# A change to a kernel

A Trainium2 kernel in Tile. Each change is traced through the code before it is run; then its result is given, and at the end why.

## The inputs

From the reference program:

~~~python
D_MODEL = 1024
BATCH = 1
SEQ = 128
DEPTH = 2
DEC_BATCH = 1
DEC_SEQ = 256
PAST_LEN = 128
GRID_W = 64
HEAD_DIM = 64
BRANCH_W = D_MODEL // 2
GLA_HEADS = 4
GLA_DV = BRANCH_W // GLA_HEADS
GLA_DK = GLA_DV // 2
GLA_LOWRANK = 16
GLA_TAU = 16.0
GLA_CHUNK = 32
SWA_Q_HEADS = BRANCH_W // HEAD_DIM
SWA_KV_HEADS = 2
SWA_GROUP = SWA_Q_HEADS // SWA_KV_HEADS
SWA_WINDOW = 128
SWA_BLOCK = 128
NA_HEADS = BRANCH_W // HEAD_DIM
NA_ROWS = 8
NA_COLS = 16
MLP_HIDDEN = 4 * D_MODEL
ROPE_BASE = 10000.0
EPS = 1e-6
Q_BLOCK = 128
SPLIT_SIZES = (
    GLA_HEADS * GLA_DK, GLA_HEADS * GLA_DK, GLA_HEADS * GLA_DV, GLA_HEADS * GLA_DV,
    GLA_LOWRANK, GLA_LOWRANK,
    SWA_Q_HEADS * HEAD_DIM, SWA_KV_HEADS * HEAD_DIM, SWA_KV_HEADS * HEAD_DIM,
    NA_HEADS * HEAD_DIM, NA_HEADS * HEAD_DIM, NA_HEADS * HEAD_DIM,
    D_MODEL, D_MODEL, D_MODEL,
)
IN_W = sum(SPLIT_SIZES)
kernel_name = "hybrid_prefix_diffusion_trunk_step"
~~~

The reference program's inputs, by name, type and shape:

~~~text
x_prompt: float32 [1, 128, 1024]
x_sample: float32 [1, 256, 1024]
state_gla: float32 [1, 2, 2, 4, 64, 128]
cache_swa_k: float32 [1, 2, 128, 2, 64]
cache_swa_v: float32 [1, 2, 128, 2, 64]
cache_na_k: float32 [1, 2, 128, 8, 64]
cache_na_v: float32 [1, 2, 128, 8, 64]
c: float32 [1, 1024]
c_ctx: float32 [1024]
w_mod: float32 [2, 1024, 6144]
b_mod: float32 [2, 6144]
norm1: float32 [2, 1024]
norm2: float32 [2, 1024]
w_in: float32 [2, 1024, 6944]
w_a2_f: float32 [2, 16, 256]
b_a_f: float32 [2, 256]
w_a2_b: float32 [2, 16, 256]
b_a_b: float32 [2, 256]
gla_onorm: float32 [2, 128]
qn_swa: float32 [2, 64]
kn_swa: float32 [2, 64]
sink_swa: float32 [2, 8]
qn_na: float32 [2, 64]
kn_na: float32 [2, 64]
rpb_na: float32 [2, 8, 15, 31]
w_pa: float32 [2, 512, 1024]
w_pb: float32 [2, 512, 1024]
w_pc: float32 [2, 512, 1024]
w_o: float32 [2, 1024, 1024]
w_fc1: float32 [2, 1024, 4096]
w_fc2: float32 [2, 4096, 1024]
~~~

## The kernel

This version passes the check below. Parts that the changes do not touch are left out, as marked.

~~~python
from contextlib import ExitStack
import numpy as np
import concourse.bass as bass
import concourse.tile as tile
from concourse import mybir
from concourse._compat import with_exitstack
F32 = mybir.dt.float32
F32R = mybir.dt.float32r
U8 = mybir.dt.uint8
I32 = mybir.dt.int32
AF = mybir.ActivationFunctionType
ALU = mybir.AluOpType
AX = mybir.AxisListType
D = 1024
KT = 8
T = 384
DEPTH = 2
HID = 4096
EPS = 1e-6
BIG = 1.0e30
LEVELS = (64, 32, 16, 8, 4, 2, 1)
OFF = dict(aq=0, ak=256, av=512, ar=1024, al=1536, bq=1568, bk=2080, bv=2208, cq=2336, ck=2848, cv=3360)
GOFF = dict(a=3872, b=4896, c=5920)
CONDS = ((0, slice(0, 128)), (1, slice(128, 384)))
_PAR = [("c", 16)]
# ... lines 26 to 28 left out
PAR = {}
# ... lines 30 to 33 left out
NPAR = _o
@with_exitstack
def trunk_kernel(ctx: ExitStack, tc: tile.TileContext, A: dict):
    nc = tc.nc
    PSUM = bass.MemoryType.PSUM
    pers = ctx.enter_context(tc.tile_pool(name="pers", bufs=1))
    wpool = ctx.enter_context(tc.tile_pool(name="wpool", bufs=3))
    small = ctx.enter_context(tc.tile_pool(name="small", bufs=4))
    npool = ctx.enter_context(tc.tile_pool(name="npool", bufs=1))
    pmm = ctx.enter_context(tc.tile_pool(name="pmm", bufs=4, space=PSUM))
    pbx = ctx.enter_context(tc.tile_pool(name="pbx", bufs=3, space=PSUM))
    pmd = ctx.enter_context(tc.tile_pool(name="pmd", bufs=1, space=PSUM))
    dram = ctx.enter_context(tc.tile_pool(name="dram", bufs=1, space=bass.MemoryType.DRAM))
    def act(out, in_, func=AF.Copy, **kw):
        nc.scalar.activation(out=out, in_=in_, func=func, **kw)
    def tt(out, a, b, op):
        nc.vector.tensor_tensor(out=out, in0=a, in1=b, op=op)
    def stt(out, a, s, b, op0, op1):
        nc.vector.scalar_tensor_tensor(out=out, in0=a, scalar=s, in1=b, op0=op0, op1=op1)
    def ts(out, a, s1, op0, s2=None, op1=None):
        if op1 is None:
            nc.vector.tensor_scalar(out, a, s1, None, op0=op0)
        else:
            nc.vector.tensor_scalar(out, a, s1, s2, op0=op0, op1=op1)
    def mm(out, lhsT, rhs, start=True, stop=True):
        nc.tensor.matmul(out, lhsT, rhs, start=start, stop=stop)
    def mid(ap, n):
        p, m = ap.shape
        return ap.rearrange("p (o m) -> p o m", o=1).to_broadcast([p, n, m])
    def last(ap, n):
        p, m = ap.shape
        return ap.rearrange("p (m o) -> p m o", o=1).to_broadcast([p, m, n])
    def load(name, shape, dt=F32):
        t = pers.tile(shape, dt, name=name)
        nc.sync.dma_start(out=t, in_=A[name])
        return t
    par = load("par", [128, NPAR])
    ident = load("ident", [128, 128])
    def P(n):
        return par[:, PAR[n]]
    xt = {}
    def alloc_x(ct):
        return pers.tile([128, T], F32, tag=f"x{ct}", name=f"x{ct}")
    xdram = dram.tile([D, T], F32, name="xdram")
    def load_x(ct, src):
        xt[ct] = alloc_x(ct)
        nc.sync.dma_start(out=xt[ct], in_=src[ct * 128:(ct + 1) * 128, :])
    for ct in range(KT):
        load_x(ct, A["x"])
    ones = pers.tile([128, 256], F32, name="ones")
    nc.vector.memset(ones, 1.0)
    sT = pers.tile([128, KT, 32], F32, name="sT")
    nc.gpsimd.memset(sT, 0.0)
    th = small.tile([128, 16], F32, tag="s16", name="th")
# ... lines 88 to 90 left out
    consts = {}
    def late_consts():
        consts["swam"] = load("swam", [128, 2, T])
        for name, shape in (("lvl", [128, len(LEVELS) * 128]), ("colok", [128, 64])):
            r = wpool.tile([128, 1024], F32, tag="raw", name="mraw", bufs=NRAW)[:, :shape[1]]
            nc.sync.dma_start(out=r, in_=A[name])
            consts[name] = pers.tile(shape, U8, name=name)
# ... lines 98 to 101 left out
        for i in range(2):
            t_ = pers.tile([128, 640], F32, name=f"tb{i}")
# ... lines 104 to 106 left out
    def rstd(ss, n, inv):
        xe = small.tile([128, 16], F32, tag="rx", name="rx")[:, :n]
        y = small.tile([128, 16], F32, tag="ry", name="ry")[:, :n]
        t = small.tile([128, 16], F32, tag="rt", name="rt")[:, :n]
        ts(xe, ss, inv, ALU.mult, EPS, ALU.add)
        ts(y.bitcast(I32), xe.bitcast(I32), -0.5, ALU.mult, 1597463007.0, ALU.add)
        ts(xe, xe, -0.5, ALU.mult)
        for _ in range(3):
            tt(t, y, y, ALU.mult)
            tt(t, t, xe, ALU.mult)
            stt(y, t, 1.5, y, ALU.add, ALU.mult)
        return y
    class Unit:
        alloc = None
        pre = None
        def __init__(self, srcs, comp, split=True, needs=()):
            self.srcs, self.comp, self.split, self.needs = srcs, comp, split, needs
        def load(self):
            if self.alloc:
                self.raw = self.alloc()
            else:
                self.raw = wpool.tile([128, 1024], F32, tag="raw", name="raw", bufs=NRAW)
            for dst, src in self.srcs:
                nc.sync.dma_start(out=dst(self.raw), in_=src)
        def cut(self):
            if not self.split:
                return
            self.hi = wpool.tile([128, 1024], F32R, tag="whi", name="whi", bufs=NHI)
            self.lo = wpool.tile([128, 1024], F32R, tag="wlo", name="wlo", bufs=NHI)
            n = self.n
            act(self.hi[:, :n], self.raw[:, :n])
            tt(self.lo[:, :n], self.raw[:, :n], self.hi[:, :n], ALU.subtract)
    units = []
    def add_unit(srcs, comp, n=1024, split=True, needs=()):
        u = Unit(srcs, comp, split, needs)
        u.n = n
        units.append(u)
    modcol = [pers.tile([128, 48, 2], F32, name=f"modcol{l}") for l in range(DEPTH)]
    a1 = [pers.tile([128, KT, 2], F32, name=f"a1_{l}") for l in range(DEPTH)]
    a2 = [pers.tile([128, KT, 2], F32, name=f"a2_{l}") for l in range(DEPTH)]
    g1 = [pers.tile([128, KT, 2], F32, name=f"g1_{l}") for l in range(DEPTH)]
    mdst = {}
    def mod_cols(l, acc, n, pt, dst, bias):
        for i in range(n):
            nc.tensor.transpose(pt[:, i, :], acc[:, i * 128:(i + 1) * 128], ident)
        v = pt.rearrange("p n (j r) -> p n r j", j=4)[:, :, 0:2, :]
        nc.vector.tensor_reduce(out=dst, in_=v, axis=AX.X, op=ALU.add)
        tt(dst, dst, last(bias, 2), ALU.add)
    def mod_units(l, cc, acc_alloc, raw_alloc=None):
        w = A["w_mod"][l].rearrange("(k p) n -> p k n", p=128)
        out = []
        for u in range(4):
            def comp(un, u=u):
                if u == 0:
                    mdst["ps"] = pmd.tile([128, 512], F32, tag="md", name="md")
# ... lines 162 to 166 left out
                if u == 3:
                    acc = acc_alloc()
                    act(acc, ps)
                    pc = pbx.tile([128, 4, 128], F32, tag="bx", name="pc")
# ... lines 171 to 183 left out
    def mod_first(kt, raws, acc_alloc):
        w = A["w_mod"][0].rearrange("(k p) n -> p k n", p=128)
        class U:
            needs, n, pre = (), 0, None
            def load(self):
                self.raw = []
                for s_ in range(2):
                    r = raws(s_)
                    nc.sync.dma_start(out=r, in_=w[:, :, s_ * D + kt * 128:s_ * D + kt * 128 + 128])
                    self.raw.append(r)
            def cut(self):
                pass
            def comp(self, _):
                ps = pmd.tile([128, 4, 128], F32, tag="md", name="md")
                for s_ in range(2):
                    for k in range(KT):
                        j = k % 4
                        mm(ps[32 * j:32 * j + 32, s_, :], sT[:, k, :], self.raw[s_][:, k, :], k < 4, k >= 4)
                acc = acc_alloc()[:, 0:256]
                act(acc, ps[:, 0:2, :].rearrange("p s n -> p (s n)"))
                m = modcol[0][:, 0:16, :].rearrange("p (s k) c -> p k s c", s=2)[:, kt]
                mod_cols(0, acc, 2, ps[:, 2:4, :], m, P("bm0")[:, 0:16].rearrange("p (s k) -> p k s", s=2)[:, kt])
                stt(a1[0][:, kt, :], m[:, 1, :], 1.0, P("n10")[:, kt:kt + 1].to_broadcast([128, 2]), ALU.add, ALU.mult)
        return U()
    nst = {}
    def norm_acc(ct):
        sq = npool.tile([128, T], F32, tag="nsq", name="nsq", bufs=2)
        act(sq, xt[ct], AF.Square)
        if ct == 0:
            nst["acc"] = npool.tile([128, T], F32, tag="nacc", name="nacc", bufs=1)
# ... lines 214 to 216 left out
        if ct < KT - 2:
            return
        src = nst["acc"] if ct == KT - 2 else sq
        ps = pbx.tile([128, 4], F32, tag="bx", name="nss")
        for t in range(3):
            mm(ps[:, t:t + 1], src[:, t * 128:(t + 1) * 128], ones[:, 0:1])
        if ct == KT - 2:
            nst["ss"] = small.tile([128, 4], F32, tag="nss", name="nsum", bufs=1)
            ts(nst["ss"][:, 0:3], ps[:, 0:3], 1.0 / D, ALU.mult, EPS, ALU.add)
        else:
            nst["ps"] = ps
    hs = {}
    def norm_head():
        n = small.tile([128, 16], F32, tag="nch", name="nch", bufs=1)
# ... lines 231 to 234 left out
        for _ in range(3):
            for c in range(3):
                c1 = slice(c, c + 1)
                stt(t[:, c1], y[:, c1], xh[:, c1], y[:, c1], ALU.mult, ALU.mult)
            stt(y, t, 1.5, y, ALU.add, ALU.mult)
        pr = pbx.tile([128, T], F32, tag="bx", name="nrs")
        for c in range(3):
            mm(pr[:, c * 128:(c + 1) * 128], y[:, c:c + 1].to_broadcast([128, 128]), ident)
        rs = npool.tile([128, T], F32, tag="nacc", name="nrb", bufs=1)
        act(rs, pr)
        nst["pr"], nst["rs"] = pr, rs
        hs["hh"] = pers.tile([128, KT, T], F32R, tag="hh", name="hh")
        hs["hl"] = pers.tile([128, KT, T], F32R, tag="hl", name="hl")
    def norm_kt(kt, sc, sh, halloc):
        hh, hl = hs["hh"][:, kt, :], hs["hl"][:, kt, :]
        u = npool.tile([128, T], F32, tag="nsq", name="nu", bufs=2)
        tt(u, xt[kt], nst["pr"] if kt == 0 else nst["rs"], ALU.mult)
        h = halloc()
        for c, s_ in CONDS:
            act(hh[:, s_], u[:, s_], AF.Identity, scale=sc[:, kt, c:c + 1], bias=sh[:, kt, c:c + 1])
            ts(h[:, s_], u[:, s_], sc[:, kt, c:c + 1], ALU.mult, sh[:, kt, c:c + 1], ALU.add)
        tt(hl, h, hh, ALU.subtract)
    tasks = []
    done = set()
    def spawn(name, gen):
        tasks.append((name, gen))
    def step(width=2):
        for name, gen in tasks[:width]:
            try:
                with tc.high_priority(offset=HP):
                    next(gen)
            except StopIteration:
                tasks.remove((name, gen))
                done.add(name)
    def drain(names):
        n = 0
        while not all(x in done for x in names):
            step()
            n += 1
            assert n < 100000
    def run(us, rate, la_load=4, la_cut=2):
        n = len(us)
        for i in range(-la_load, n):
            if i + la_load < n:
                us[i + la_load].load()
            if 0 <= i + la_cut < n and i + la_cut >= 0:
                us[i + la_cut].cut()
            if i >= 0:
                u = us[i]
                if u.needs:
                    drain(u.needs)
                if u.pre:
                    u.pre()
                u.comp(u)
                for _ in range(rate(i) if callable(rate) else rate):
                    step()
    def feat_units(w, c0, nk, xin, evac, first_needs=(), nc_=2):
        out = []
        stt_ = {}
        kk = 8 // nc_
        nu = nk // kk
        wid = 128 * nc_
        for u in range(nu):
            def comp(un, u=u):
                hh, hl = xin()
                for c in range(nc_):
                    if u == 0:
                        stt_[c] = pmm.tile([128, T], F32, tag="mm", name="mmf")
                    ps = stt_[c]
                    for i in range(kk):
                        kt = kk * u + i
                        a = i * wid + c * 128
                        wh, wl = un.hi[:, a:a + 128], un.lo[:, a:a + 128]
                        mm(ps, wh, hh(kt), kt == 0, False)
                        mm(ps, wh, hl(kt), False, False)
                        mm(ps, wl, hh(kt), False, kt == nk - 1)
                    if u == nu - 1:
                        evac(c, ps)
            src = w[u * kk * 128:(u + 1) * kk * 128, c0:c0 + wid].rearrange("(k p) n -> p k n", p=128)
            un = Unit([(lambda r: r.rearrange("p (k n) -> p k n", k=kk), src)], comp,
                      needs=first_needs if u == 0 else ())
            un.n = 1024
            out.append(un)
        return out
    def tok_units(l, pieces, evac):
# ... lines 320 to 323 left out
        for u in range(4):
            def comp(un, u=u):
                for t in range(3):
                    if u == 0:
                        stt_[t] = pmm.tile([128, 512], F32, tag="mm", name="mmt")
# ... lines 329 to 349 left out
    def h_in():
        hh, hl = hs["hh"], hs["hl"]
        return (lambda k: hh[:, k, :]), (lambda k: hl[:, k, :])
    def x_update(l, ct, ps, gate):
        for c, s in CONDS:
            stt(xt[ct][:, s], ps[:, s], gate[:, ct, c:c + 1], xt[ct][:, s], ALU.mult, ALU.add)
    def mixer(l, mp):
        M = {}
        us = []
        def mt(shape, tag, bufs, name, dt=F32):
            return mp.tile(shape, dt, tag=tag, name=name, bufs=bufs)
        def t2(name, n=512):
            return mt([128, 512], "t2", 4, name)[:, :n]
        def t3(name):
            return mt([128, 770], "t3", 6, name)
        def w25(name):
            return mt([128, 640], "w25", 4, name)
        def bx(shape, name):
            return pbx.tile(shape, F32, tag="bx", name=name)
# ... lines 369 to 382 left out
        def new_oT(m):
            M["oTh" + m] = mt([128, 4, T], "oTh", 2, "oTh", F32R)
            M["oTl" + m] = mt([128, 4, T], "oTl", 2, "oTl", F32R)
        def prep():
            kctx = t2("kctx", 128)
            nc.sync.dma_start(out=kctx, in_=A["cache_swa_k"][0, l].rearrange("t h d -> t (h d)"))
            nc.sync.dma_start(out=M["vB"][:, 3, :], in_=A["cache_swa_v"][0, l].rearrange("t h d -> t (h d)"))
            kc2 = t2("kc2")
            nc.sync.dma_start(out=kc2, in_=A["cache_na_k"][0, l].rearrange("t h d -> t (h d)"))
            nc.sync.dma_start(out=M["vC"][:, 3, :], in_=A["cache_na_v"][0, l].rearrange("t h d -> t (h d)"))
            rope = consts["rope"]
            tq = M["tq"]
            ts(M["gq"], P(f"qs{l}"), 0.125, ALU.mult)
            ts(M["gc"], P(f"qc{l}"), 0.125, ALU.mult)
            ts(M["on"], P(f"on{l}"), 0.5, ALU.mult)
            for i, (g, s) in enumerate(((P(f"qs{l}"), 0.125), (P(f"ks{l}"), 1.0))):
                gv = g.rearrange("p (a h e) -> p a h e", a=2, h=2)
                for t in range(2):
                    stt(tq[:, 2 * i, t, :], rope[:, 0, t, :], s, g, ALU.mult, ALU.mult)
                    sv = rope[:, 1, t, :].rearrange("p (a h e) -> p a h e", a=2, h=2)
                    ov = tq[:, 2 * i + 1, t, :].rearrange("p (a h e) -> p a h e", a=2, h=2)
                    for h in range(2):
                        stt(ov[:, :, h, :], sv[:, :, h, :], s, gv[:, :, 1 - h, :], ALU.mult, ALU.mult)
            yield
            ps = bx([128, 128], "pk")
            nc.tensor.transpose(ps, kctx, ident)
            act(M["kTB"][:, 384:512], ps)
            ps = bx([128, 4, 128], "pk")
            for j in range(4):
                nc.tensor.transpose(ps[:, j, :], kc2[:, j * 128:(j + 1) * 128], ident)
            act(M["kTC"][:, :, 128:256], ps)
            nc.vector.tensor_copy(M["kTC"][:, :, 512:640], M["kTC"][:, :, 128:256])
            yield
        def b_norm(t):
            a = qk[t]
            sq = t3("sq")[:, :640]
            act(sq, a, AF.Square)
            ss = small.tile([128, 16], F32, tag="ss", name="ss")
            nc.vector.tensor_reduce(out=ss[:, 0:10], in_=sq.rearrange("p (h d) -> p h d", d=64), axis=AX.X, op=ALU.add)
            yield
            y = rstd(ss[:, 0:10], 10, 1.0 / 64)
            a3 = a.rearrange("p (h d) -> p h d", d=64)
            tt(a3, a3, last(y, 64), ALU.mult)
            yield
            if t == 0:
                o = t3("bo")[:, :640]
                tt(o[:, :512].rearrange("p (j t d) -> p t j d", j=4, t=2), a[:, :512].rearrange("p (t j d) -> p t j d", t=2, j=4),
                   M["gq"].rearrange("p (o q d) -> p o q d", o=1, q=1).to_broadcast([128, 2, 4, 64]), ALU.mult)
                tt(o[:, 512:].rearrange("p (h d) -> p h d", d=64), a3[:, 8:10, :], mid(P(f"ks{l}"), 2), ALU.mult)
                nc.gpsimd.dma_start(out=A["o_swa_k"][l], in_=o[:, 512:])
                a = o
            else:
                o1, o2 = t3("o1")[:, :640], t3("o2")[:, :640]
                for i, (c0, nh) in enumerate(((0, 8), (512, 2))):
                    av = a[:, c0:c0 + nh * 64]
                    tC, tS = M["tq"][:, 2 * i, t - 1, :], M["tq"][:, 2 * i + 1, t - 1, :]
                    tt(o1[:, c0:c0 + nh * 64].rearrange("p (h d) -> p h d", d=64), av.rearrange("p (h d) -> p h d", d=64),
                       mid(tC, nh), ALU.mult)
                    a5 = av.rearrange("p (n a h e) -> p n a h e", a=2, h=2, e=16)
                    o5 = o2[:, c0:c0 + nh * 64].rearrange("p (n a h e) -> p n a h e", a=2, h=2, e=16)
                    s4 = tS.rearrange("p (o a h e) -> p o a h e", o=1, a=2, h=2)
                    for h in range(2):
                        tt(o5[:, :, :, h, :], a5[:, :, :, 1 - h, :], s4[:, :, :, h, :].to_broadcast([128, nh, 2, 16]), ALU.mult)
                v = "p (t j d) -> p t j d"
                tt(a[:, :512].rearrange("p (j t d) -> p t j d", j=4, t=2), o1[:, :512].rearrange(v, t=2, j=4),
                   o2[:, :512].rearrange(v, t=2, j=4), ALU.add)
                tt(a[:, 512:], o1[:, 512:], o2[:, 512:], ALU.add)
            yield
            ps = bx([128, 4, 128], "pq")
            for j in range(4):
                nc.tensor.transpose(ps[:, j, :], a[:, j * 128:(j + 1) * 128], ident)
            act(M["qTB"][:, :, t * 128:(t + 1) * 128], ps)
            ps = bx([128, 128], "pk")
            nc.tensor.transpose(ps, a[:, 512:], ident)
            act(M["kTB"][:, t * 128:(t + 1) * 128], ps)
            yield
        def c_norm(t, z, isk):
            ss = small.tile([128, 16], F32, tag="ss", name="ss")
            sq = t2("csq")
            act(sq, z, AF.Square)
            nc.vector.tensor_reduce(out=ss[:, 0:8], in_=sq.rearrange("p (h d) -> p h d", d=64), axis=AX.X, op=ALU.add)
            yield
            y = rstd(ss[:, 0:8], 8, 1.0 / 64)
            z3 = z.rearrange("p (h d) -> p h d", d=64)
            tt(z3, z3, last(y, 64), ALU.mult)
            yield
            if isk and t == 0:
                kn = t2("kn")
                tt(kn.rearrange("p (h d) -> p h d", d=64), z3, mid(P(f"kr{l}"), 8), ALU.mult)
                nc.gpsimd.dma_start(out=A["o_na_k"][l], in_=kn)
            c0 = (0, 256, 384)[t]
            dst, g = (M["kTC"][:, :, c0:c0 + 128], P(f"kc{l}")) if isk else (M["qTC"][:, :, t * 128:(t + 1) * 128], M["gc"])
            ps = bx([128, 4, 128], "pq")
            for j in range(4):
                nc.tensor.transpose(ps[:, j, :], z[:, j * 128:(j + 1) * 128], ident)
            act(dst, ps, AF.Identity, scale=g)
            yield
        def attn_prompt(m):
            qT = M["qT" + m]
            for half in range(2):
                r = slice(64 * half, 64 * half + 64)
                ps = bx([128, 4, 128], "sp")
                for j in range(4):
                    kk = M["kTB"][r, 0:128] if m == "B" else M["kTC"][r, j, 0:128]
                    mm(ps[:, j, :], qT[r, j, 0:128], kk)
                mx = small.tile([128, 8], F32, tag="mx", name="mx")
                nc.vector.tensor_reduce(out=mx[:, 0:4], in_=ps, axis=AX.X, op=ALU.max)
                if m == "B":
                    sk = P(f"sink{l}")[:, 4 * half:4 * half + 4]
                    tt(mx[:, 0:4], mx[:, 0:4], sk, ALU.max)
                ts(mx[:, 4:8], mx[:, 0:4], -1.0, ALU.mult)
                pr = t2("pr")
                pr3 = pr.rearrange("p (j k) -> p j k", j=4)
                dn = small.tile([128, 8], F32, tag="dn", name="dn")
                for j in range(4):
                    act(pr3[:, j, :], ps[:, j, :], AF.Exp, bias=mx[:, 4 + j:5 + j], accum_out=dn[:, j:j + 1])
                if m == "B":
                    tt(dn[:, 4:8], sk, mx[:, 0:4], ALU.subtract)
                    act(dn[:, 4:8], dn[:, 4:8], AF.Exp)
                    tt(dn[:, 0:4], dn[:, 0:4], dn[:, 4:8], ALU.add)
                yield
                nc.vector.reciprocal(dn[:, 0:4], dn[:, 0:4])
                tt(pr3, pr3, last(dn[:, 0:4], 128), ALU.mult)
                pp = bx([128, 4, 128], "pp")
                for j in range(4):
                    nc.tensor.transpose(pp[:, j, :], pr3[:, j, :], ident)
                pT = t2("pT").rearrange("p (j k) -> p j k", j=4)
                act(pT, pp)
                yield
                po = bx([128, 4, 128], "po")
                for j in range(4):
                    v = M["vB"][:, 0, r] if m == "B" else M["vC"][:, 0, (2 * j + half) * 64:(2 * j + half) * 64 + 64]
                    mm(po[r, j, :], v, pT[:, j, :])
                act(M["oTh" + m][r, :, 0:128], po[r])
                tt(M["oTl" + m][r, :, 0:128], po[r], M["oTh" + m][r, :, 0:128], ALU.subtract)
                yield
        def attn_pair(m, j):
            qT = M["qT" + m]
            pv = []
            for half in range(2):
                r = slice(64 * half, 64 * half + 64)
                h = j + 4 * half if m == "B" else 2 * j + half
                if m == "C":
                    stg = t2("stg", 384)
                    rp = A["rpb"]
                    for pr in range(2):
                        nc.sync.dma_start(
                            out=stg[64 * pr:64 * pr + 64, :].rearrange("p (j c) -> p j c", j=6),
                            in_=bass.AP(tensor=rp.tensor,
                                        offset=rp.offset + l * 64 * 3720 + h * 465 + (5 - pr) * 31 + 15,
                                        ap=[[3719, 64], [31, 6], [1, 64]]))
                    tb = consts["tb"][h % 2]
                    nc.vector.copy_predicated(out=tb[:, 128:512].rearrange("p (j c) -> p j c", j=6),
                                              mask=mid(consts["colok"], 6),
                                              data=stg.rearrange("p (j c) -> p j c", j=6))
                sc = t3("sc").rearrange("p (t k) -> p t k", t=2)
                mx = small.tile([128, 4], F32, tag="mx2", name="mx2")
                dn = small.tile([128, 2], F32, tag="dn2", name="dn2")
                for t in range(2):
                    ps = bx([128, T], "ps")
                    q = qT[r, j, 128 + 128 * t:256 + 128 * t]
                    if m == "B":
                        mm(ps, q, M["kTB"][r, 128:512])
                        nc.vector.tensor_tensor_reduce(
                            out=sc[:, t, 0:T], in0=ps, in1=consts["swam"][:, t, :], scale=1.0,
                            scalar=P(f"sink{l}")[:, h:h + 1], op0=ALU.add, op1=ALU.max, accum_out=mx[:, t:t + 1])
                    else:
                        o = 256 - 128 * t
                        mm(ps, q, M["kTC"][r, j, o:o + T])
                        o = 256 - 256 * t
                        nc.vector.tensor_tensor_reduce(
                            out=sc[:, t, 0:T], in0=ps, in1=tb[:, o:o + T], scale=1.0,
                            scalar=-3.0e38, op0=ALU.add, op1=ALU.max, accum_out=mx[:, t:t + 1])
                yield
                n = T
                if m == "B":
                    n = T + 1
                    nc.vector.tensor_copy(sc[:, :, T:T + 1], P(f"sink{l}")[:, h:h + 1].to_broadcast([128, 2]).rearrange("p (t o) -> p t o", o=1))
                ts(mx[:, 2:4], mx[:, 0:2], -1.0, ALU.mult)
                for t in range(2):
                    act(sc[:, t, 0:n], sc[:, t, 0:n], AF.Exp, bias=mx[:, 2 + t:3 + t], accum_out=dn[:, t:t + 1])
                nc.vector.reciprocal(dn, dn)
                for t in range(2):
                    ts(sc[:, t, 0:T], sc[:, t, 0:T], dn[:, t:t + 1], ALU.mult)
                yield
                pT = t3("pT")[:, :768].rearrange("p (c q) -> p c q", c=3)
                for t in range(2):
                    pp = bx([128, 3, 128], "pp")
                    for c in range(3):
                        s = c if (m == "B" or t == 0) else (c + 2) % 3
                        nc.tensor.transpose(pp[:, s, :], sc[:, t, c * 128:(c + 1) * 128], ident)
                    act(pT[:, :, t * 128:(t + 1) * 128], pp)
                pv.append((r, 64 * half if m == "B" else 64 * h, pT))
                yield
            po = bx([128, 256], "po")
            for c in range(3):
                for r, o, pT in pv:
# ... lines 580 to 583 left out
        def gla_pre():
            ps = bx([32, T], "pal")
            for t in range(3):
                nc.tensor.transpose(ps[:, t * 128:(t + 1) * 128], M["al"][:, t, :], ident)
# ... lines 588 to 592 left out
            FP = mt([128, 2, 2, T], "qTB", 1, "FP")
            e = []
            for d in range(2):
                e.append(t3("e")[:, :768].rearrange("p (a t) -> p a t", a=2))
                for p in range(2):
                    ps = bx([128, T], "pz")
                    i = 2 * d + p
                    mm(ps, wa2[:, i * 128:(i + 1) * 128], alT)
                    b = P(f"ba{l}")[:, i:i + 1]
                    act(e[d][:, p, :], ps, AF.Abs, bias=b)
                    ts(FP[:, d, p, :], ps, b, ALU.add, 0.0, ALU.min)
                    yield
            for d in range(2):
                act(e[d], e[d], AF.Exp, scale=-1.0)
            for d in range(2):
                act(e[d], e[d], AF.Ln, bias=1.0)
            yield
            tot = mt([128, 2], "tot", 1, "tot")
            for d in range(2):
                tt(e[d], FP[:, d], e[d], ALU.subtract)
                for p in range(2):
                    L = e[d][:, p, :]
                    F = FP[:, d, p, :]
                    for c0, n in ((0, 128), (128, 256)):
                        if d == 0:
                            nc.vector.tensor_tensor_scan(F[:, c0:c0 + n], ones[:, 0:n], L[:, c0:c0 + n], 0.0, op0=ALU.mult, op1=ALU.add)
                        else:
                            nc.vector.memset(F[:, c0:c0 + 1], 0.0)
                            nc.vector.tensor_tensor_scan(F[:, c0 + 1:c0 + n], ones[:, 0:n - 1], L[:, c0:c0 + n - 1], 0.0, op0=ALU.mult, op1=ALU.add)
                    if d == 1:
                        tt(tot[:, p:p + 1], F[:, T - 1:T], L[:, T - 1:T], ALU.add)
                yield
            M["FP"], M["tot"] = FP, tot
        def gla_main():
            qa, ka = M["aqk"][:, 0:2, :], M["aqk"][:, 2:4, :]
            FP = M["FP"]
            S0 = mt([128, 2, 4, 128], "vC", 1, "S0")
            nc.vector.memset(S0, 0.0)
            for d in range(2):
                for hp in range(2):
                    nc.sync.dma_start(
                        out=S0[64 * hp:64 * hp + 64, d].rearrange("d (g h) v -> h d g v", h=2)[hp],
                        in_=A["state_gla"][0, l, d].rearrange("(g h) d v -> h d g v", h=2)[hp])
            As5 = mt([128, 5, 2, 2, 128], "kTC", 1, "As")
            As = [As5[:, i] for i in range(3)]
            def products(Q, K, t, put, c0=0, s=None):
                s = t if s is None else s
                for hp in range(2):
                    ps = bx([128, 2, 128], "pA")
                    r = slice(64 * hp, 64 * hp + 64)
                    for g in range(2):
                        mm(ps[:, g, :], K[r, g, s * 128 - c0:s * 128 - c0 + 128], Q[r, g, t * 128 - c0:t * 128 - c0 + 128])
                    put(hp, ps)
            for t in range(3):
                products(qa, ka, t, lambda hp, ps: act(As[t][:, hp], ps, AF.Copy, scale=2.0))
                yield
            def decay(b):
                E = []
                nb = 768 // (2 * b)
                for d in range(2):
                    v = FP[:, d, :, :].rearrange("p a (n w) -> p (a n) w", w=2 * b)
                    ref = v[:, :, b - 1 + d:b + d].to_broadcast([128, nb, 2 * b])
                    dv = t3("dd")[:, :768].rearrange("p (n w) -> p n w", w=2 * b)
                    tt(dv, v, ref, ALU.subtract)
                    act(dv[:, :, 0:b], dv[:, :, 0:b], AF.Exp, scale=-1.0 / 16)
                    act(dv[:, :, b:], dv[:, :, b:], AF.Exp, scale=1.0 / 16)
                    E.append(dv)
                return E
            E = decay(LEVELS[0])
            yield
            for li, b in enumerate(LEVELS):
                Q, K = t3("Q")[:, :768], t3("K")[:, :768]
                Qv, Kv = (z.rearrange("p (n w) -> p n w", w=2 * b) for z in (Q, K))
                qv, kv = (z.rearrange("p a (n w) -> p (a n) w", w=2 * b) for z in (qa, ka))
                h1, h2 = slice(0, b), slice(b, 2 * b)
                tt(Qv[:, :, h2], qv[:, :, h2], E[0][:, :, h2], ALU.mult)
                tt(Qv[:, :, h1], qv[:, :, h1], E[1][:, :, h1], ALU.mult)
# ... lines 670 to 672 left out
                if li + 1 < len(LEVELS):
                    E = decay(LEVELS[li + 1])
                yield
                for t in range(3):
                    products(Q3, K3, t, lambda hp, ps: nc.vector.copy_predicated(
                        out=As[t][:, hp], mask=mid(consts["lvl"][:, li, :], 2), data=ps))
                    yield
            E = []
            for d in range(2):
                dd = t3("dd")[:, :512].rearrange("p (a t) -> p a t", a=2)
                v = FP[:, d, :, 128:T]
                tt(dd, v, v[:, :, 127 + d:128 + d].to_broadcast([128, 2, 256]), ALU.subtract)
                act(dd[:, :, 0:128], dd[:, :, 0:128], AF.Exp, scale=-1.0 / 16)
                act(dd[:, :, 128:], dd[:, :, 128:], AF.Exp, scale=1.0 / 16)
                E.append(dd)
            yield
            Q, K = (t3("Q")[:, :512].rearrange("p (a t) -> p a t", a=2) for _ in range(2))
# ... lines 690 to 701 left out
            QS = []
            for d in range(2):
# ... lines 704 to 706 left out
                else:
                    tb_ = small.tile([128, 2], F32, tag="tots", name="tots")
# ... lines 709 to 714 left out
            KS = t3("ks")[:, :512].rearrange("p (d a t) -> p d a t", d=2, a=2)
            fb = small.tile([128, 2], F32, tag="tots", name="fb")
# ... lines 717 to 742 left out
            for t in range(3):
                po = bx([128, 4, 128], "poA")
                for h in range(4):
                    hv = slice(h * 128, (h + 1) * 128)
                    mm(po[:, h, :], As[t][:, h % 2, h // 2, :], M["vA"][:, t, hv], True, t == 0)
                    if t:
                        c = slice((t - 1) * 128, t * 128)
                        mm(po[:, h, :], Ax[t][:, h % 2, h // 2, :], M["vA"][:, 3 - t, hv], False, False)
                        mm(po[:, h, :], QS[0][:, h // 2, c], S0[:, 0, h, :], False, False)
                        mm(po[:, h, :], QS[1][:, h // 2, c], S0[:, 1, h, :], False, True)
                sq = t2("osq")
                sq3 = sq.rearrange("p (h v) -> p h v", h=4)
                act(sq3, po, AF.Square)
                ss = small.tile([128, 16], F32, tag="ss", name="ss")
                nc.vector.tensor_reduce(out=ss[:, 0:4], in_=sq3, axis=AX.X, op=ALU.add)
                y = rstd(ss[:, 0:4], 4, 1.0 / 128)
                o = t2("on")
# ... lines 760 to 762 left out
                yield
                ps = bx([128, 4, 128], "poT")
                for h in range(4):
                    nc.tensor.transpose(ps[:, h, :], o[:, h * 128:(h + 1) * 128], ident)
                c = slice(t * 128, (t + 1) * 128)
                act(M["oThA"][:, :, c], ps, AF.Identity, scale=M["on"])
                stt(M["oTlA"][:, :, c], ps, M["on"], M["oThA"][:, :, c], ALU.mult, ALU.subtract)
                yield
        def after(names, gen):
            while not all(n in done for n in names):
                yield
            yield from gen
        N = lambda s: f"{s}.{l}"
        def ev_c0(t, ps):
            act(M["al"][:, t, :], ps[:, 0:32])
            nc.vector.tensor_copy(qk[t][:, 512:640], ps[:, 32:160])
            nc.vector.tensor_copy(M["vB"][:, t, :], ps[:, 160:288])
            if t == 0:
                nc.gpsimd.dma_start(out=A["o_swa_v"][l], in_=M["vB"][:, 0, :])
                spawn(N("prep"), prep())
            spawn(N(f"bn{t}"), b_norm(t))
            if t == 2:
                new_oT("B")
                spawn(N("aBp"), after([N("bn0"), N("prep")], attn_prompt("B")))
                for j in range(4):
                    spawn(N(f"aB{j}"), after([N(f"bn{i}") for i in range(3)] + [N("prep")], attn_pair("B", j)))
        def ev_cq(t, ps):
            if t == 0:
                drain([N(f"bn{i}") for i in range(3)])
            q = w25("cq")[:, :512]
            act(q, ps)
            spawn(N(f"cq{t}"), c_norm(t, q, False))
        def ev_ck(t, ps):
            if t == 0:
                drain([N(f"cq{i}") for i in range(3)])
            k = w25("ck")[:, :512]
            nc.vector.tensor_copy(k, ps)
            spawn(N(f"ck{t}"), c_norm(t, k, True))
        def ev_cv(t, ps):
            act(M["vC"][:, t, :], ps)
            if t == 0:
                nc.gpsimd.dma_start(out=A["o_na_v"][l], in_=M["vC"][:, 0, :])
            if t == 2:
                new_oT("C")
                spawn(N("aCp"), after([N("ck0")], attn_prompt("C")))
                for j in range(4):
                    spawn(N(f"aC{j}"), after([N(f"ck{i}") for i in range(3)], attn_pair("C", j)))
                spawn(N("gpre"), after([N("aBp")] + [N(f"aB{j}") for j in range(4)], gla_pre()))
        M["sr"] = {}
        def ev_ar(t, ps):
            s = t2("srt")
            act(s, ps, AF.Tanh, scale=0.5)
            M["sr"][t] = w25("sr")[:, :512]
            stt(M["sr"][t], s, 1.0, ps, ALU.add, ALU.mult)
        def ev_aqk(i, ps):
            if i == 0:
                M["aqk"] = mt([128, 4, T], "aqk", 1, "aqk")
            act(M["aqk"][:, i, :], ps, AF.Copy, scale=0.125 if i < 2 else 1.0)
        fps = {}
        for kt in range(KT):
            def comp(un, kt=kt):
                if kt == 0:
                    for c in range(4):
                        fps[c] = pmm.tile([128, T], F32, tag="mm", name="mmf")
                    for t in range(3):
                        fps[4 + t] = bx([128, 512], "mmt")
                hh, hl = hs["hh"][:, kt, :], hs["hl"][:, kt, :]
                for c in range(4):
                    wh, wl = un.hi[:, c * 128:(c + 1) * 128], un.lo[:, c * 128:(c + 1) * 128]
                    mm(fps[c], wh, hh, kt == 0, False)
                    mm(fps[c], wl, hh, False, False)
                    mm(fps[c], wh, hl, False, kt == KT - 1)
                    if kt == KT - 1:
                        ev_aqk(c, fps[c])
                for t in range(3):
                    c = slice(t * 128, (t + 1) * 128)
                    ps = fps[4 + t]
                    wh, wl = un.hi[:, 512:1024], un.lo[:, 512:1024]
                    mm(ps, hh[:, c], wh, kt == 0, False)
                    mm(ps, hh[:, c], wl, False, False)
                    mm(ps, hl[:, c], wh, False, kt == KT - 1)
                    if kt == KT - 1:
# ... lines 845 to 856 left out
        def ev_av(t, ps):
            act(M["vA"][:, t, :], ps)
        us += tok_units(l, [(OFF["av"], 512)], ev_av)
        def ev_ar2(t, ps):
            ev_ar(t, ps)
            if t == 2:
                spawn(N("gmain"), after([N("gpre"), N("aCp")] + [N(f"aC{j}") for j in range(4)], gla_main()))
# ... lines 864 to 868 left out
        def o_in(m):
            def f():
                hh, hl = M["oTh" + m.upper()], M["oTl" + m.upper()]
                return (lambda k: hh[:, k, :]), (lambda k: hl[:, k, :])
            return f
        def ev_gate(cp):
            def f(c, ps):
                thr[2 * cp + c] = mt([128, T], "thr", 2, "thr")
                act(thr[2 * cp + c], ps, AF.Tanh, scale=0.5)
            return f
# ... lines 879 to 906 left out
        def m_in():
            def g(i):
                return lambda k: mh["lo" if k < 4 else "hi"][i][:, k % 4, :]
            return g(0), g(1)
        def ev_o(cp):
            def f(c, ps):
                ct = 2 * cp + c
                x_update(l, ct, ps, g1[l])
                norm_acc(ct)
            return f
# ... lines 917 to 919 left out
    def mlp(l, fp):
        h2 = {}
        us = []
        def ev1(hp):
            def f(c, ps):
                if not h2:
                    h2["h"] = fp.tile([128, 32, T], F32R, tag="h2h", name="h2h", bufs=1)
                    h2["l"] = fp.tile([128, 32, T], F32R, tag="h2l", name="h2l", bufs=1)
                i = 2 * hp + c
                r = fp.tile([128, T], F32, tag="rl", name="rl", bufs=2)
                act(r, ps, AF.Relu)
                tt(r, r, r, ALU.mult)
                act(h2["h"][:, i, :], r)
                tt(h2["l"][:, i, :], r, h2["h"][:, i, :], ALU.subtract)
            return f
        def h2_in():
            return (lambda k: h2["h"][:, k, :]), (lambda k: h2["l"][:, k, :])
        def ev2(cp):
            def f(c, ps):
                ct = 2 * cp + c
                x_update(l, ct, ps, modcol[l][:, 40:48, :])
                if l == DEPTH - 1:
                    nc.gpsimd.dma_start(out=A["o_y"][ct * 128:(ct + 1) * 128, :], in_=xt[ct])
                else:
                    nc.gpsimd.dma_start(out=xdram[ct * 128:(ct + 1) * 128, :], in_=xt[ct])
                    norm_acc(ct)
            return f
        us += feat_units(A["w_fc1"][l], 0, KT, h_in, ev1(0), nc_=4)
        for u, un in enumerate(us):
            def pre(u=u):
                if u == 0:
                    norm_head()
                for kt in (2 * u, 2 * u + 1):
                    norm_kt(kt, a2[l], modcol[l][:, 24:32, :],
                            lambda: fp.tile([128, T], F32, tag="rl", name="nh", bufs=2))
            un.pre = pre
        for hp in range(2, 16):
# ... lines 957 to 960 left out
    def weave(us, extra, start, every):
        out = []
        extra = list(extra)
        for i, u in enumerate(us):
            out.append(u)
            if i >= start and (i - start) % every == 0 and extra:
                out.append(extra.pop(0))
        return out + extra
    import contextlib
    sched = tc.manual_schedule() if MANUAL else contextlib.nullcontext()
    with sched:
        for ct in range(KT):
            norm_acc(ct)
        for l in range(DEPTH):
            with tc.tile_pool(name=f"mix{l}", bufs=1) as mp:
                us = mixer(l, mp)
                if l == 0:
                    n = [0]
                    def raws(s_):
                        tag, b_, w_ = (("oTh", 2, 1536), ("oTl", 2, 1536), ("kTC", 1, 2560), ("vC", 1, 2048))[(0, 1, 0, 1, 2, 3)[n[0] % 6]]
                        n[0] += 1
                        return mp.tile([128, w_], F32, tag=tag, name="mraw", bufs=b_)[:, :1024].rearrange("p (k n) -> p k n", k=KT)
                    def acc():
                        return mp.tile([128, 512], F32, tag="t2", name="macc", bufs=4)
# ... lines 985 to 990 left out
                    def start():
                        norm_head()
                        pre0()
                        late_consts()
# ... lines 995 to 998 left out
                    us = mix + weave(us, ex, 2, 2)
                else:
                    norm_head()
                run(us, RATE)
            with tc.tile_pool(name=f"mlp{l}", bufs=1) as fp:
                us = mlp(l, fp)
                if l + 1 < DEPTH:
                    ex = []
                    for cc in range(12):
                        ex += mod_units(l + 1, cc, lambda: fp.tile([128, 512], F32, tag="macc", name="macc", bufs=1),
                                        lambda: fp.tile([128, 1024], F32, tag="mraw", name="mraw", bufs=2))
                    us = weave(us, ex, 4, 1)
                run(us, 0)
HP = 3000
MANUAL = False
NRAW = 3
NHI = 3
RATE = 3
def _consts():
    f = np.float32
    i = np.arange(128)
    swam = np.zeros((128, 2, 384), f)
    swam[:, 0, 128:256] = np.where(i[None, :] <= i[:, None], 0, -BIG)
    swam[:, 1, 0:128] = np.where(i[None, :] >= i[:, None], 0, -BIG)
    lvl = np.zeros((128, len(LEVELS), 128), f)
    for k, b in enumerate(LEVELS):
        blk = i // (2 * b)
        half = (i // b) % 2
        lvl[:, k, :] = (blk[:, None] == blk[None, :]) & (half[:, None] != half[None, :])
    cq = i % 64
    cs = np.clip(cq - 8, 0, 48)
    ck = np.arange(64)
    colok = ((ck[None, :] >= cs[:, None]) & (ck[None, :] < cs[:, None] + 16)).astype(f)
    n = np.arange(256)
    inv = (f(10000.0) ** (-np.arange(16, dtype=f) / f(16))).astype(f)
    ar = (n // 64).astype(f)[:, None] * inv[None, :]
    ac = (n % 64).astype(f)[:, None] * inv[None, :]
    cos = np.concatenate([np.cos(ar), np.cos(ar), np.cos(ac), np.cos(ac)], 1)
    sin = np.concatenate([-np.sin(ar), np.sin(ar), -np.sin(ac), np.sin(ac)], 1)
    rope = np.stack([cos, sin]).reshape(2, 2, 128, 64).transpose(2, 0, 1, 3).astype(f)
    return dict(ident=np.eye(128, dtype=f), swam=swam, lvl=lvl.reshape(128, -1), colok=colok, rope=rope)
def _layout(inputs):
    f = np.float32
# ... lines 1042 to 1045 left out
    def col(v):
        return v.reshape(-1, 128).T
    par[:, PAR["c"]] = np.stack([col(g["c_ctx"]), col(g["c"][0])], -1).reshape(128, 16)
    wa2 = np.zeros((DEPTH, 32, 512), f)
    for l in range(DEPTH):
# ... lines 1051 to 1053 left out
        par[:, PAR[f"bm{l}"]] = col(g["b_mod"][l])
        par[:, PAR[f"on{l}"]] = g["gla_onorm"][l][:, None]
        par[:, PAR[f"qc{l}"]] = np.tile(g["qn_na"][l], 2)[:, None]
        par[:, PAR[f"kc{l}"]] = np.tile(g["kn_na"][l], 2)[:, None]
        par[:, PAR[f"sink{l}"]] = g["sink_swa"][l][None, :]
        par[:, PAR[f"qs{l}"]] = g["qn_swa"][l][None, :]
        par[:, PAR[f"ks{l}"]] = g["kn_swa"][l][None, :]
# ... lines 1061 to 1070 left out
_OUTS = dict(o_y=(D, T), o_state=(DEPTH, 2, 4, 64, 128), o_swa_k=(DEPTH, 128, 128), o_swa_v=(DEPTH, 128, 128),
             o_na_k=(DEPTH, 128, 512), o_na_v=(DEPTH, 128, 512))
def _results(r):
    y = r["o_y"].T
    return (np.ascontiguousarray(y[None, :128]), np.ascontiguousarray(y[None, 128:]),
            r["o_state"][None],
            r["o_swa_k"].reshape(1, DEPTH, 128, 2, 64), r["o_swa_v"].reshape(1, DEPTH, 128, 2, 64),
            r["o_na_k"].reshape(1, DEPTH, 128, 8, 64), r["o_na_v"].reshape(1, DEPTH, 128, 8, 64))
def kernel(**inputs):
# ... lines 1080 to 1085 left out
    for k, a in _layout(inputs).items():
        arrays[f"in_{k}_dram"] = a
        aps[k] = nc.dram_tensor(f"in_{k}_dram", a.shape, _mybir.dt.from_np(a.dtype), kind="ExternalInput").ap()
    for k, s in _OUTS.items():
        aps[k] = nc.dram_tensor(f"out_{k}_dram", s, F32, kind="ExternalOutput").ap()
# ... lines 1091 to 1095 left out
~~~

## The check

Each version is built for the chip and then run in the instruction-level simulator with its race detector on. The run must end, and the outputs must be finite and agree with the reference within bounds. A version can fail by a data race, a semaphore race, a deadlock, NaN or inf, wrong values, a read of memory that it has not written, or a refusal by the build. The simulator fills memory that was never written with NaN and refuses most reads of bytes that still belong to an earlier tile. Tile gives a tile its slot at its first write; tiles of one tag take their slots in the order in which the code first writes them, while other ready work may be reordered; a deadlock over slots is found when the kernel is built.

## Change 1, to the kernel above

~~~diff
--- before.py
+++ after.py
@@ -256,10 +256,18 @@
         tt(hl, h, hh, ALU.subtract)
     tasks = []
     done = set()
-    def spawn(name, gen):
-        tasks.append((name, gen))
-    def step(width=2):
-        for name, gen in tasks[:width]:
+    fronts = set()
+    def spawn(name, gen, front=False):
+        if front:
+            k = 0
+            while k < len(tasks) and tasks[k][0] in fronts:
+                k += 1
+            tasks.insert(k, (name, gen))
+            fronts.add(name)
+        else:
+            tasks.append((name, gen))
+    def step(width=None):
+        for name, gen in tasks[:width or WIDTH]:
             try:
                 with tc.high_priority(offset=HP):
                     next(gen)
@@ -276,9 +284,11 @@
         n = len(us)
         for i in range(-la_load, n):
             if i + la_load < n:
-                us[i + la_load].load()
+                with tc.high_priority(offset=HL):
+                    us[i + la_load].load()
             if 0 <= i + la_cut < n and i + la_cut >= 0:
-                us[i + la_cut].cut()
+                with tc.high_priority(offset=HC):
+                    us[i + la_cut].cut()
             if i >= 0:
                 u = us[i]
                 if u.needs:
@@ -479,12 +489,14 @@
             yield
         def attn_prompt(m):
             qT = M["qT" + m]
-            for half in range(2):
+            pss = [bx([128, 4, 128], "sp") for _ in range(2)]
+            for j in range(4):
+                for half in range(2):
+                    r = slice(64 * half, 64 * half + 64)
+                    kk = M["kTB"][r, 0:128] if m == "B" else M["kTC"][r, j, 0:128]
+                    mm(pss[half][:, j, :], qT[r, j, 0:128], kk)
+            for half, ps in enumerate(pss):
                 r = slice(64 * half, 64 * half + 64)
-                ps = bx([128, 4, 128], "sp")
-                for j in range(4):
-                    kk = M["kTB"][r, 0:128] if m == "B" else M["kTC"][r, j, 0:128]
-                    mm(ps[:, j, :], qT[r, j, 0:128], kk)
                 mx = small.tile([128, 8], F32, tag="mx", name="mx")
                 nc.vector.tensor_reduce(out=mx[:, 0:4], in_=ps, axis=AX.X, op=ALU.max)
                 if m == "B":
@@ -519,10 +531,10 @@
         def attn_pair(m, j):
             qT = M["qT" + m]
             pv = []
-            for half in range(2):
-                r = slice(64 * half, 64 * half + 64)
-                h = j + 4 * half if m == "B" else 2 * j + half
-                if m == "C":
+            heads = [j, j + 4] if m == "B" else [2 * j, 2 * j + 1]
+            rows = [slice(0, 64), slice(64, 128)]
+            if m == "C":
+                for tb, h in zip(consts["tb"], heads):
                     stg = t2("stg", 384)
                     rp = A["rpb"]
                     for pr in range(2):
@@ -531,28 +543,24 @@
                             in_=bass.AP(tensor=rp.tensor,
                                         offset=rp.offset + l * 64 * 3720 + h * 465 + (5 - pr) * 31 + 15,
                                         ap=[[3719, 64], [31, 6], [1, 64]]))
-                    tb = consts["tb"][h % 2]
                     nc.vector.copy_predicated(out=tb[:, 128:512].rearrange("p (j c) -> p j c", j=6),
                                               mask=mid(consts["colok"], 6),
                                               data=stg.rearrange("p (j c) -> p j c", j=6))
-                sc = t3("sc").rearrange("p (t k) -> p t k", t=2)
-                mx = small.tile([128, 4], F32, tag="mx2", name="mx2")
+            scs = [t3("sc").rearrange("p (t k) -> p t k", t=2) for _ in range(2)]
+            mxs = [small.tile([128, 4], F32, tag="mx2", name="mx2") for _ in range(2)]
+            for t in range(2):
+                ps = [bx([128, T], "ps") for _ in range(2)]
+                o = 256 - 128 * t
+                for r, p_ in zip(rows, ps):
+                    mm(p_, qT[r, j, 128 + 128 * t:256 + 128 * t], M["kTB"][r, 128:512] if m == "B" else M["kTC"][r, j, o:o + T])
+                o = 256 - 256 * t
+                for i, h in enumerate(heads):
+                    bias, floor = ((consts["swam"][:, t, :], P(f"sink{l}")[:, h:h + 1]) if m == "B" else
+                                   (consts["tb"][i][:, o:o + T], -3.0e38))
+                    nc.vector.tensor_tensor_reduce(out=scs[i][:, t, 0:T], in0=ps[i], in1=bias, scale=1.0, scalar=floor,
+                                                   op0=ALU.add, op1=ALU.max, accum_out=mxs[i][:, t:t + 1])
+            for half, (r, h, sc, mx) in enumerate(zip(rows, heads, scs, mxs)):
                 dn = small.tile([128, 2], F32, tag="dn2", name="dn2")
-                for t in range(2):
-                    ps = bx([128, T], "ps")
-                    q = qT[r, j, 128 + 128 * t:256 + 128 * t]
-                    if m == "B":
-                        mm(ps, q, M["kTB"][r, 128:512])
-                        nc.vector.tensor_tensor_reduce(
-                            out=sc[:, t, 0:T], in0=ps, in1=consts["swam"][:, t, :], scale=1.0,
-                            scalar=P(f"sink{l}")[:, h:h + 1], op0=ALU.add, op1=ALU.max, accum_out=mx[:, t:t + 1])
-                    else:
-                        o = 256 - 128 * t
-                        mm(ps, q, M["kTC"][r, j, o:o + T])
-                        o = 256 - 256 * t
-                        nc.vector.tensor_tensor_reduce(
-                            out=sc[:, t, 0:T], in0=ps, in1=tb[:, o:o + T], scale=1.0,
-                            scalar=-3.0e38, op0=ALU.add, op1=ALU.max, accum_out=mx[:, t:t + 1])
                 yield
                 n = T
                 if m == "B":
@@ -637,12 +645,13 @@
             As = [As5[:, i] for i in range(3)]
             def products(Q, K, t, put, c0=0, s=None):
                 s = t if s is None else s
+                ps = [bx([128, 2, 128], "pA") for _ in range(2)]
+                for g in range(2):
+                    for hp in range(2):
+                        r = slice(64 * hp, 64 * hp + 64)
+                        mm(ps[hp][:, g, :], K[r, g, s * 128 - c0:s * 128 - c0 + 128], Q[r, g, t * 128 - c0:t * 128 - c0 + 128])
                 for hp in range(2):
-                    ps = bx([128, 2, 128], "pA")
-                    r = slice(64 * hp, 64 * hp + 64)
-                    for g in range(2):
-                        mm(ps[:, g, :], K[r, g, s * 128 - c0:s * 128 - c0 + 128], Q[r, g, t * 128 - c0:t * 128 - c0 + 128])
-                    put(hp, ps)
+                    put(hp, ps[hp])
             for t in range(3):
                 products(qa, ka, t, lambda hp, ps: act(As[t][:, hp], ps, AF.Copy, scale=2.0))
                 yield
@@ -779,8 +788,8 @@
             nc.vector.tensor_copy(M["vB"][:, t, :], ps[:, 160:288])
             if t == 0:
                 nc.gpsimd.dma_start(out=A["o_swa_v"][l], in_=M["vB"][:, 0, :])
-                spawn(N("prep"), prep())
-            spawn(N(f"bn{t}"), b_norm(t))
+                spawn(N("prep"), prep(), front=FRONT)
+            spawn(N(f"bn{t}"), b_norm(t), front=FRONT)
             if t == 2:
                 new_oT("B")
                 spawn(N("aBp"), after([N("bn0"), N("prep")], attn_prompt("B")))
@@ -791,13 +800,13 @@
                 drain([N(f"bn{i}") for i in range(3)])
             q = w25("cq")[:, :512]
             act(q, ps)
-            spawn(N(f"cq{t}"), c_norm(t, q, False))
+            spawn(N(f"cq{t}"), c_norm(t, q, False), front=FRONT)
         def ev_ck(t, ps):
             if t == 0:
                 drain([N(f"cq{i}") for i in range(3)])
             k = w25("ck")[:, :512]
             nc.vector.tensor_copy(k, ps)
-            spawn(N(f"ck{t}"), c_norm(t, k, True))
+            spawn(N(f"ck{t}"), c_norm(t, k, True), front=FRONT)
         def ev_cv(t, ps):
             act(M["vC"][:, t, :], ps)
             if t == 0:
@@ -1009,7 +1018,11 @@
                                         lambda: fp.tile([128, 1024], F32, tag="mraw", name="mraw", bufs=2))
                     us = weave(us, ex, 4, 1)
                 run(us, 0)
-HP = 3000
+HP = 0
+FRONT = True
+WIDTH = 2
+HC = 0
+HL = 0
 MANUAL = False
 NRAW = 3
 NHI = 3
~~~

### Trace

1. The hunks, in order.
 - `spawn`/`step`: adds set `fronts`, a `front` insertion and `WIDTH`. It touches only the order in which generators are advanced.
 - `run`: wraps `load()` and `cut()` in `tc.high_priority` with `HL`, `HC`.
 - `attn_prompt`: two `sp` tiles (pool `pbx`, tag `bx`, 3 slots) are written first, and both halves are read later.
 - `attn_pair`: both heads of a pair are scored in the first step. It holds two `sc` (tag `t3`, 6), two `mx2` (4), two `ps` at a time (`bx`), and both `tb` tables.
 - `products`: two `pA` tiles are filled with g outer and hp inner, and `put` is called afterwards.
 - `ev_c0`, `ev_cq`, `ev_ck`: `front=FRONT`.
 - Constants: `HP` goes from 3000 to 0; `FRONT=True`, `WIDTH=2`, `HC=HL=0`.

2. `spawn`. The first front spawn is `prep`: k=0 on a list without fronts. `bn0` goes in after `prep`, then `bn1`, `bn2`. At t=2 `aBp, aB0..aB3` are appended. Later `cq0..2` and `ck0..2` go in ahead of the non-front tasks still in the list. Can a waiter occupy both places of `tasks[:2]` while its supplier stands behind it? `aBp` waits on `bn0`, `prep`; `aB*` on `bn*`, `prep`; `aC*` on `ck*`; `gpre` on `aBp`, `aB*`; `gmain` on `gpre`, `aCp`, `aC*`. Every supplier stands earlier in the list. `tasks[:width or WIDTH]` is a copy, so the removal inside the loop is safe. No endless `drain`.

3. New order against data. `aC*` does not name `prep`, yet reads `M["kTC"]` columns 128:256 and 512:640, which `prep` writes. Could it be traced first and read bytes not yet written? `prep` is at the head of the list from the first spawn, and `drain([N(f"ck...` style waits aside, `aB*` stand before `aC*` and wait for `prep`. `aCp` names only `ck0`, but reads `qTC[..., 0:128]` from `cq0`; `drain([N(f"cq{i}") for i in range(3)])` in `ev_ck` at t=0 closes that.

4. A test for slots. First writes within a tag follow code order. If, walking the code in trace order, the live tiles of each tag never exceed its slots, the earliest unfinished instruction can always get its slot, so no cycle forms. The peaks are therefore counted in trace order. At most two non-front tasks are started but unfinished, since only the first two places advance and fronts are inserted ahead of them; a preempted task keeps its place before the unstarted ones.

5. `bx`, 3 slots. In `attn_prompt`, the `sp` tile of half 1 now lives across yields: its `tensor_reduce` and the four `Exp` reads come only after half 0 has yielded three times. At step 1 two are live. Half 0's `Exp` calls finish with `pss[0]`, leaving one. Step 2 adds `pp`: 2. Step 3 adds `po`: 2. Meanwhile the other running task may be `attn_pair`: t=0 takes two `ps`, 2+1=3; both are read by `tensor_tensor_reduce` before the t=1 pair is written, so again 3. Then `pp` singly, 2, and `po`, 2. With `b_norm`, `c_norm` or `gpre`: one tile each inside a step, 2.
 Can two prompts hold a tile together? `aBp` stands at the front of the non-fronts, and `aCp` comes behind four `aB` tasks, so `aBp` is finished when `aCp` reaches place two. `products` takes two, and it is in `gmain`, which waits for `aCp`. The kt units of `mixer` take three (`fps[4 + t] = bx(...)`) before that layer's tasks are spawned. The peak is exactly 3; it fits.

6. Would a cycle still arise through `t2`? `pr` of half 1 is first written after `pT` of half 0, and `pT` needs `pp`, a `bx` tile. That would close a loop only if `pp` had to wait for `pss[1]`; by step 5 another slot comes free without it.
 `t2` itself, 4 slots: a prompt holds one, across a yield. The C pair's two `stg` add at most two, and each is released by its `copy_predicated`. `c_norm` holds `csq` only within its step. At most 4.

7. `t3`, 6 slots. A pair holds `sc0`, `sc1` after step 1; at `pT0` three are live, then `sc0` is finished by its transposes, leaving `sc1`, `pT0`. At `pT1` three again, then two until `po`. Two pairs interleaved: 2+3=5. `gpre` beside `aC3` holds two `e` tiles: 2+3=5. `b_norm` is over before any B pair starts, by the wait on all `bn`. Fits.

8. `mx2`, 4 slots: a pair now holds two until half 0's `Exp`, then one until half 1's. Two pairs: 4. No third pair is started (step 4). `dn2` is first written and last read inside one step of its half. Fits.

9. Semantics of `attn_pair`. For B, `heads=[j, j+4]` equals `j + 4 * half`; for C `[2*j, 2*j+1]`, and `h % 2` equals the index i, so `consts["tb"][i]` is the same table. `zip(consts["tb"], heads)` needs a sequence of two; the lines that fill it are left out, though the loop `for i in range(2)` makes two tiles. Offsets: t=0 gives kTC 256:640 and tb 256:640; t=1 gives kTC 128:512 and tb 0:384; as removed. Sink floor for B and -3.0e38 for C are kept. `r, h, sc, mx` are rebound per half, and `pv.append` uses the right ones.
 Is a `tb` overwritten by the next pair before this pair reads it? Both the write and both reads lie in one generator step, and Tile orders a later write after those reads.

10. TensorE and banks. Adjacent matmuls now use rows 0:64 and 64:128, which may run together. The Trainium skill's PSUM page says two row tiles must not write one bank × quadrant at once. Here `pss[0]`/`pss[1]`, `ps[0]`/`ps[1]` and `ps[hp]` are separate tiles, and PSUM tiles are padded to a bank, so the concurrent writes hit different banks. Reuse of a bank waits for the evacuating reader. Each column group is a single start/stop matmul: its start clears bits, not data, so the j or g groups already written in that bank remain, as that page states.
 Operands are unchanged in memory: q and k share rows `r`, and the DVE takes one PSUM input plus one SBUF input.

11. `products`. The `put` calls follow both fills and run immediately, so `As[t][:, hp]` and `li` have the right values. Other callers in `gla_main` are partly left out; the signature and the order of `put(0)`, `put(1)` are kept.

12. `run`. With `la_load=4` and `NRAW=3`, after `load(i+4)` the uncut raws of split units are at most i+2, i+3, i+4: 3. With `la_cut=2`, `whi` holds i, i+1, i+2: 3. Trace order is unaltered. Offset 0 only places these at the current priority; dependencies are still tracked. `mod_units` and the unit lines around `oTh` for A are partly left out; the change does not edit them, though tasks may now reach `gmain` at a different point relative to units.

13. Weighing. No certain fault was found. The riskiest access is the half 1 `sp` tile held across yields in a three-slot tag; it is closed by the count 2+1=3, with the t=0 scores read before the t=1 scores are written. What remains is the placement of `oTh`'s third tile in lines left out. The forecast is that the version passes.

Verdict before the run: it passes the check (chance of passing: 85 in 100).

### Result

The version passed the check.

## Why change 1 passed

A near version deadlocked:

~~~text
DeadlockException: Deadlock detected!
Tile S0_9248 (needed by I-9249, InstMemset from kernel.py::640) is waiting for a slot of tag 'vC' of pool 'mix1' (bufs=1); all of that tag's slots are held by vC_7242.
Tile sc_8273 (needed by I-8307, InstTensorCopy from kernel.py::570) is waiting for a slot of tag 't3' of pool 'mix1' (bufs=6); all of that tag's slots are held by pT_8031, pT_8042, pT_8053, sc_8215, sc_8255, sc_8264.
Tile pp_8288 (needed by I-8289, InstMatmult from kernel.py::583) is waiting for a slot of tag 'bx' of pool 'pbx' (bufs=3); all of that tag's slots are held by pp_8283, ps_8276, ps_8279.
[cut]
~~~

From that version to this one (the hunks that bear on the fault; 5 others are left out):

~~~diff
--- before.py
+++ after.py
@@ -542,26 +544,22 @@
                                         offset=rp.offset + l * 64 * 3720 + h * 465 + (5 - pr) * 31 + 15,
                                         ap=[[3719, 64], [31, 6], [1, 64]]))
-                    tb = consts["tb"][h % 2]
                     nc.vector.copy_predicated(out=tb[:, 128:512].rearrange("p (j c) -> p j c", j=6),
                                               mask=mid(consts["colok"], 6),
                                               data=stg.rearrange("p (j c) -> p j c", j=6))
-                sc = t3("sc").rearrange("p (t k) -> p t k", t=2)
-                mx = small.tile([128, 4], F32, tag="mx2", name="mx2")
+            scs = [t3("sc").rearrange("p (t k) -> p t k", t=2) for _ in range(2)]
+            mxs = [small.tile([128, 4], F32, tag="mx2", name="mx2") for _ in range(2)]
+            for t in range(2):
+                ps = [bx([128, T], "ps") for _ in range(2)]
+                o = 256 - 128 * t
+                for r, p_ in zip(rows, ps):
+                    mm(p_, qT[r, j, 128 + 128 * t:256 + 128 * t], M["kTB"][r, 128:512] if m == "B" else M["kTC"][r, j, o:o + T])
+                o = 256 - 256 * t
+                for i, h in enumerate(heads):
+                    bias, floor = ((consts["swam"][:, t, :], P(f"sink{l}")[:, h:h + 1]) if m == "B" else
+                                   (consts["tb"][i][:, o:o + T], -3.0e38))
+                    nc.vector.tensor_tensor_reduce(out=scs[i][:, t, 0:T], in0=ps[i], in1=bias, scale=1.0, scalar=floor,
+                                                   op0=ALU.add, op1=ALU.max, accum_out=mxs[i][:, t:t + 1])
+            for half, (r, h, sc, mx) in enumerate(zip(rows, heads, scs, mxs)):
                 dn = small.tile([128, 2], F32, tag="dn2", name="dn2")
-                for t in range(2):
-                    ps = bx([128, T], "ps")
-                    q = qT[r, j, 128 + 128 * t:256 + 128 * t]
-                    if m == "B":
-                        mm(ps, q, M["kTB"][r, 128:512])
-                        nc.vector.tensor_tensor_reduce(
-                            out=sc[:, t, 0:T], in0=ps, in1=consts["swam"][:, t, :], scale=1.0,
-                            scalar=P(f"sink{l}")[:, h:h + 1], op0=ALU.add, op1=ALU.max, accum_out=mx[:, t:t + 1])
-                    else:
-                        o = 256 - 128 * t
-                        mm(ps, q, M["kTC"][r, j, o:o + T])
-                        o = 256 - 256 * t
-                        nc.vector.tensor_tensor_reduce(
-                            out=sc[:, t, 0:T], in0=ps, in1=tb[:, o:o + T], scale=1.0,
-                            scalar=-3.0e38, op0=ALU.add, op1=ALU.max, accum_out=mx[:, t:t + 1])
                 yield
                 n = T
@@ -1022,5 +1021,5 @@
 HP = 0
 FRONT = True
-WIDTH = 4
+WIDTH = 2
 HC = 0
 HL = 0
~~~

The risky place is tag `t3`, `t3` having 6 slots that `attn_pair` tiles share, and the line that protects it is `WIDTH = 2`.

In the passing version a pair holds `sc0` and `sc1`, then briefly three tiles while a `pT` is filled, then two. `tasks[:width or WIDTH]` advances only two tasks, so at most one pair holds two while the other reaches three: 5 of 6.

The near version has `WIDTH = 4`. There a pair carries `pT` of half 0 and `sc` of half 1 across a yield, so four pairs can ask for 8 of 6. The message shows the overload: three `pT` and three `sc` fill `t3`, and `sc_8273` waits. Likely its scores sit in `ps_8276` and `ps_8279`, whose `tensor_tensor_reduce` must write that `sc`. With `pp_8283` they fill `bx`, so `pp_8288` cannot be written, and the transposes that would free an older `sc` stall. `S0_9248` waiting for `vC` is likely downstream, since `gla_main` follows the `aC` tasks.

The deciding rule, finite slots per tag given at first write, comes from the message and the stated check. Changing `WIDTH` alone was not run.

On a chip. No chip run of this version is shown, and a pass in the simulator leaves that open.

The trace in hindsight. Steps 4 and 7 together decided it: two started tasks, then 2+3=5 of 6 `t3` slots; both recount correctly. Step 3 has one unsupported quotation: "`drain([N(f"ck...` style waits" names no printed line; the printed drains of that style wait on `bn` and `cq`. Its conclusion stands on the `aB` order and the `cq` drain.

Step 13 names the held `sp` tile as riskiest; the near run points to `t3` and the task width instead. Step 6 omits `kctx`, `kc2`, `kn`, `macc`, `srt` and `gla_main`'s `osq` and `on`, and step 7 omits `gla_main`'s own `t3` tiles; the build settles that these slots suffice. The pass also settles the doubts resting on left-out lines: the table list in step 9, other `products` callers in step 11, and `oTh` for A in steps 12 and 13.

To carry over. When a change alters how many generator tasks advance together, multiply the tiles each task keeps across its yields by that width, add what one task holds beyond that inside a step, and compare with the tag's slots, including PSUM tiles whose reader must first write a tile of that tag.
